# A change to a kernel

A Trainium2 kernel in Tile. Each change is traced through the code before it is run; then its result is given, and at the end why.

## The inputs

From the reference program:

~~~python
D_MODEL = 1024
BATCH = 1
SEQ = 512
DEPTH = 1
ATTN_HEADS = 8
ATTN_KV_HEADS = 2
ATTN_HEAD_DIM = 128
IDX_HEADS = 4
IDX_HEAD_DIM = 64
TOPK_MAX = 256
Q_BLOCK = 128
ROPE_THETA = 500000.0
ROPE_FRACTION = 4
SSD_EXPAND = 2
SSD_D_INNER = SSD_EXPAND * D_MODEL
SSD_HEAD_DIM = 64
SSD_HEADS = SSD_D_INNER // SSD_HEAD_DIM
SSD_GROUPS = 4
SSD_STATE = 128
SSD_CONV = 4
SSD_CHUNK = 128
SSD_CONV_CH = SSD_D_INNER + 2 * SSD_GROUPS * SSD_STATE
MEM_LEN = 256
MEM_HEADS = 4
MEM_HEAD_DIM = D_MODEL // MEM_HEADS
PEER_HEADS = 8
PEER_N_KEYS = 128
PEER_N_EXPERTS = PEER_N_KEYS * PEER_N_KEYS
PEER_KEY_DIM = 128
PEER_TOPK = 16
PEER_TOKEN_BLOCK = 128
N_BRANCHES = 2
EPS = 1e-6
IN_SPLIT_SIZES = (
    ATTN_HEADS * ATTN_HEAD_DIM,
    ATTN_KV_HEADS * ATTN_HEAD_DIM,
    ATTN_KV_HEADS * ATTN_HEAD_DIM,
    IDX_HEADS * IDX_HEAD_DIM,
    IDX_HEAD_DIM,
    IDX_HEADS,
    SSD_D_INNER,
    SSD_CONV_CH,
    SSD_HEADS,
    N_BRANCHES * D_MODEL,
)
DEPTH_2 = 2
DIFF_HEADS = 4
def setup_inputs(seed=0):
    out = dict(first_inputs(seed))
    for name, value in second_inputs(seed + 1).items():
        if name != "x":
            out[name + "_2"] = value
    for name, value in third_inputs(seed + 2).items():
        if name != "x":
            out[name + "_3"] = value
    return out
def setup_inputs(seed=0):
    import zlib
    import numpy as np
    out = dict(_drawn_inputs(seed))
    spreads = {}
    factors = {}
    for name, (base, spread) in spreads.items():
        noise = np.random.default_rng([zlib.crc32(name.encode()), seed]).standard_normal(out[name].shape)
        drawn = base * np.exp(spread * noise) if base else spread * noise
        out[name] = __import__('jax').numpy.asarray(drawn.astype(out[name].dtype))
    for name, factor in factors.items():
        out[name] = (out[name] * factor).astype(out[name].dtype)
    return out
~~~

## The kernel

This version passes the check below. Parts that the changes do not touch are left out, as marked.

~~~python
import math
from contextlib import ExitStack, contextmanager
import numpy as np
import concourse.bass as bass
import concourse.tile as tile
from concourse import mybir
F32 = mybir.dt.float32
F32R = mybir.dt.float32r
BF16 = mybir.dt.bfloat16
I32 = mybir.dt.int32
U32 = mybir.dt.uint32
AF = mybir.ActivationFunctionType
# ... lines 13 to 17 left out
T = 512
NT = 4
D = 1024
# ... lines 21 to 67 left out
def pack(I):
# ... lines 69 to 80 left out
    g["w_z"] = tpack(z, 512)
# ... lines 82 to 90 left out
    g["w_gates"] = fpack(w[:, 7012:])
    g["w_attn_branch"] = fpack(a["w_attn_branch"][0])
    ws = a["w_ssd_branch"][0].reshape(4, 512, 1024)
    g["w_ssd_branch"] = np.stack([
# ... lines 95 to 144 left out
    g["ln3"] = np.concatenate([a[f"ln{i}_{s}_3"] for i in (1, 2, 3) for s in ("g", "b")], axis=0)
    g.update(make_consts())
    return {k: np.ascontiguousarray(v) for k, v in g.items()}
class Build:
    def __init__(self, tc, A, out, ctx):
        self.tc, self.nc, self.A, self.out, self.ctx = tc, tc.nc, A, out, ctx
        p = lambda name, bufs, **k: ctx.enter_context(tc.tile_pool(name=name, bufs=bufs, **k))
# ... lines 152 to 168 left out
    def pools(self, **kw):
        with ExitStack() as st:
            ps = {}
            for name, spec in kw.items():
                bufs, side = spec if isinstance(spec, tuple) else (spec, None)
                k = {"side": side} if side else {}
                ps[name] = st.enter_context(
                    self.tc.tile_pool(name=name, bufs=bufs, reuse_waits="tile", **k))
            yield [ps[n] for n in kw] if len(ps) > 1 else ps[next(iter(kw))]
    def banks(self, **kinds):
        self.ps_open.close()
        self.kinds = kinds
        self.ps_pool = self.ps_open.enter_context(
            self.tc.tile_pool(name="ps", bufs=8, space=PSUM, reuse_waits="tile"))
    def psum(self, kind="pl"):
        return self.ps_pool.tile([128, 512], F32, name=kind, tag=kind, bufs=self.kinds[kind])
    def sm(self, n, tag, dt=F32):
        return self.small.tile([128, n], dt, name=tag, tag=tag)
    def pair(self, pool, shape, tag):
        return (pool.tile(shape, F32R, name=tag + "h", tag=tag + "h"),
                pool.tile(shape, F32R, name=tag + "l", tag=tag + "l"))
    def split(self, h, l, src):
        self.nc.scalar.activation(h, src, AF.Copy)
        self.nc.vector.tensor_sub(l, src, h.bitcast(F32))
    def wload(self, src, k, n):
        raw = self.raw.tile([128, 1024], F32, name="wr", tag="wr")
        rv = raw[:, :k * n].rearrange("p (k n) -> p k n", k=k)
        self.nc.sync.dma_start(rv, src)
        h, l = self.pair(self.wsp, [128, 1024], "w")
        self.split(h[:, :k * n], l[:, :k * n], raw[:, :k * n])
        return (h[:, :k * n].rearrange("p (k n) -> p k n", k=k),
                l[:, :k * n].rearrange("p (k n) -> p k n", k=k))
    def mm3(self, ps, a, b, start, stop):
        mm = self.nc.tensor.matmul
        mm(ps, a[0], b[0], start=start, stop=False)
        mm(ps, a[0], b[1], start=False, stop=False)
        mm(ps, a[1], b[0], start=False, stop=stop)
    def mm1(self, ps, a, b, start=True, stop=True):
        self.nc.tensor.matmul(ps, a, b, start=start, stop=stop)
    def g_lin_f(self, x, kt, wd, tiles, evac, n=512, c0=0):
        for i in tiles:
            w = self.wload(wd[i], kt, 128)
            ps = self.psum()
            m = 2 if self.fresh > 0 and n == 512 else 1
            self.fresh -= 1
            for j in range(0, n, n // m):
                c = slice(c0 + j, c0 + j + n // m)
                for k in range(kt):
                    self.mm3(ps[:, j:j + n // m], (w[0][:, k], w[1][:, k]), (x[0][:, k, c], x[1][:, k, c]),
                             k == 0, k == kt - 1)
            evac(i, ps[:, :n])
            yield
    def g_lin_t(self, x, kt, wd, blocks, nw, evac, tts=range(NT), xk=0):
        for i in blocks:
            ws = [self.wload(wd[i, j], 2, nw) for j in range(kt // 2)]
            for t in tts:
                ps = self.psum()
                for k in range(kt):
                    w = ws[k // 2]
                    c = slice(t * 128, t * 128 + 128)
                    self.mm3(ps[:, :nw], (x[0][:, xk + k, c], x[1][:, xk + k, c]),
                             (w[0][:, k % 2], w[1][:, k % 2]), k == 0, k == kt - 1)
                evac(i, t, ps[:, :nw])
                yield
    def lin_f(self, *a, **k):
        for _ in self.g_lin_f(*a, **k):
            pass
    def lin_t(self, *a, **k):
        for _ in self.g_lin_t(*a, **k):
            pass
    def weave(self, main, fill, per):
        due = 0.0
        for _ in main:
            due += per
            while due >= 1.0:
                due -= 1.0
                next(fill, None)
        for _ in fill:
            pass
# ... lines 248 to 251 left out
    def xa(self):
        return self.pair(self.xap, [128, 8, 512], "xa")
# ... lines 254 to 256 left out
    def transposes(self, srcs, rows=128):
        ps = self.psum("pt")
        for i, s in enumerate(srcs):
            self.nc.tensor.transpose(ps[:rows, i * 128:(i + 1) * 128], s, self.ident)
        return ps[:rows, :len(srcs) * 128]
# ... lines 262 to 289 left out
    def layer_norm(self, src, dst, g, b, eps=1e-5):
        nc = self.nc
        st = self.small.tile([128, 2, 6], F32, name="bn", tag="bn")
        for i in range(2):
            nc.vector.bn_stats(st[:, i], src[:, i * 512:(i + 1) * 512])
        mv = self.sm(2, "mv")
        nc.vector.bn_aggr(mv, st)
# ... lines 297 to 299 left out
    def softmax(self, p, lg, scale, normalize=True):
# ... lines 301 to 303 left out
        nc.vector.tensor_scalar(m, m, -scale, None, op0=ALU.mult)
        nc.scalar.activation(p, lg, AF.Exp, bias=m, scale=scale, accum_out=s)
# ... lines 306 to 318 left out
    def ffn(self, x, name, evac):
        nc, A = self.nc, self.A
        g, u, d = A["ffn_g" + name], A["ffn_u" + name], A["ffn_d" + name]
        with self.pools(ffp=2, fft=3) as (fp, ft):
            for lo, n in [(0, 2)] + [(j, 4) for j in range(2, 22, 4)]:
                f = self.pair(fp, [128, 4, 512], "f")
                for i in range(n):
                    sg = ft.tile([128, 512], F32, name="sg")
                    pr = ft.tile([128, 512], F32, name="pr")
                    self.lin_f(x, 8, g, [lo + i], lambda _, ps: nc.scalar.activation(sg, ps, AF.Silu))
                    self.lin_f(x, 8, u, [lo + i], lambda _, ps: nc.vector.tensor_mul(pr, sg, ps))
                    self.split(f[0][:, i], f[1][:, i], pr)
                last = lo + n == 22
                ws = [[self.wload(d[h, lo // 2 + j], 2, 512) for j in range(n // 2)] for h in range(2)]
                order = [(t, h) for h in range(2) for t in range(NT)]
                for t, h in sorted(order) if last else order:
                    ps = self.psum()
                    c = slice(t * 128, t * 128 + 128)
                    for k in range(n):
                        w = ws[h][k // 2]
                        self.mm3(ps, (f[0][:, k, c], f[1][:, k, c]), (w[0][:, k % 2], w[1][:, k % 2]),
                                 k == 0, k == n - 1)
                    evac(t, h, lo == 0, last, ps)
    def t5_tiles(self, pool):
        nc, A = self.nc, self.A
        out = []
        with self.pools(t5=2) as tp:
# ... lines 346 to 351 left out
            for h in range(4):
                ps = self.psum()
# ... lines 354 to 360 left out
                out.append(b)
# ... lines 362 to 364 left out
    def diff_mix(self, x, mix, bias, c31):
        nc, A = self.nc, self.A
        with self.pools(da=1, dw=1, dq=2, ds=6, dt=2) as (da, dw, dq, ds, dtp):
# ... lines 368 to 385 left out
            def heads(h):
                q, k = self.pair(dq, [128, 512], "dq"), self.pair(dq, [128, 512], "dk")
                qk[h] = q, k
                yield from self.g_lin_f(x, 8, w, [h], lambda _, ps: self.split(q[0], q[1], ps))
                yield from self.g_lin_f(x, 8, w, [4 + h], lambda _, ps: self.split(k[0], k[1], ps))
            def gated_conv(i):
                z = dw.tile([128, 512], F32, name="gcz")
                y = dw.tile([128, 512], F32, name="gcy")
                yield from self.g_lin_f(x, 8, w, [12 + i], lambda _, ps: nc.scalar.activation(z, ps, AF.Copy))
                yield from self.g_lin_f(x, 8, w, [16 + i], lambda _, ps: nc.vector.tensor_mul(z, z, ps))
# ... lines 396 to 399 left out
                yield from self.g_lin_f(x, 8, w, [8 + i], lambda _, ps: nc.vector.tensor_mul(y, y, ps))
                self.split(mix[0][:, 4 + i], mix[1][:, 4 + i], y)
            def attention(h):
                q, k = qk.pop(h)
                a = dq.tile([128, 4, 128], F32, name="ao")
                for qb in range(NT):
# ... lines 406 to 408 left out
                    for m in range(2):
                        r = slice(64 * m, 64 * m + 64)
                        l = self.psum("pa")
                        w1 = max(n, 256)
                        self.mm3(l[:, :w1], (q[0][r, c], q[1][r, c]), (k[0][r, :w1], k[1][r, :w1]), True, True)
# ... lines 414 to 419 left out
                        ps.append((lg, self.softmax(lg[:, :n], lg[:, :n], 1.0, normalize=False)))
                    (p0, (s0, r0)), (p1, (_, r1)) = ps
# ... lines 422 to 424 left out
                    nc.scalar.activation(pt[:, :n], self.transposes([p0[:, s * 128:s * 128 + 128] for s in range(qb + 1)]), AF.Copy)
                    o = self.psum("po")
                    for s in range(qb + 1):
                        sc, hc = slice(s * 128, s * 128 + 128), slice(h * 128, h * 128 + 128)
                        self.mm1(o[:, :128], pt[:, sc], v[:, s, hc], s == 0, s == qb)
                    nc.scalar.activation(a[:, qb], o[:, :128], AF.Copy, scale=r0)
                    yield
# ... lines 432 to 439 left out
            self.lin_t(x, 8, A["w_even_v"], [0], 512, lambda _, t, ps: nc.scalar.activation(v[:, t], ps, AF.Copy))
            for _ in heads(0):
                pass
            def fill():
                for h in range(4):
                    if h < 3:
                        yield from heads(h + 1)
                    yield from gated_conv(h)
            def main():
                for h in range(4):
                    yield from attention(h)
            self.weave(main(), fill(), 1.34)
    def second_block(self, x):
        nc, A = self.nc, self.A
# ... lines 454 to 460 left out
        for layer in range(2):
# ... lines 462 to 465 left out
            xa = self.xa()
            self.rms_f(nrm, x, gain(4 * layer), xa)
# ... lines 468 to 470 left out
            with self.pools(mixp=1) as mp:
                if layer == 0:
                    mix = self.pair(mp, [128, 8, 512], "mix")
                    self.diff_mix(xa, mix, *bias)
                    wo = A["w_out_even"]
                else:
                    mix = self.sgu_mix(xa, gp)
                    wo = A["w_out_odd"]
                with self.pools(fo=1) as fo:
                    g = gain(4 * layer + 1)
                    f = fo.tile([128, 4, D], F32, name="f")
                    def evac(i, t, ps):
                        nc.scalar.activation(f[:, t, i * 512:(i + 1) * 512], ps, AF.Copy)
# ... lines 484 to 487 left out
            xa = self.xa()
            with self.pools(accp=1) as ap:
                self.rms_f(nrm, x, gain(4 * layer + 2), xa)
                g = gain(4 * layer + 3)
                acc = ap.tile([128, 4, D], F32, name="acc")
                def evac(t, h, first, last, ps):
                    o = acc[:, t, h * 512:(h + 1) * 512]
# ... lines 495 to 498 left out
                    if last and h == 1:
                        self.post_rms(nrm, acc[:, t], g, x, t)
                self.ffn(xa, str(layer), evac)
        whole.close()
    def sgu_mix(self, x, gp):
        nc, A = self.nc, self.A
        with self.pools(sg=1, sw=2) as (sg, sw):
            u = sg.tile([128, 4, D], F32, name="u")
            v = sg.tile([128, 4, D], F32, name="v")
            vp = self.pair(sg, [128, 4, D], "vp")
# ... lines 509 to 513 left out
            wp = self.pair(sg, [128, 8, 128], "swp")
# ... lines 515 to 517 left out
            def ev(i, t, ps):
                nc.scalar.activation(v[:, t, (i - 2) * 512:(i - 1) * 512], ps, AF.Gelu)
                if i == 3:
                    self.layer_norm(v[:, t], v[:, t], lg, lb)
                    self.split(vp[0][:, t], vp[1][:, t], v[:, t])
            def eu(i, t, ps):
                nc.scalar.activation(u[:, t, i * 512:(i + 1) * 512], ps, AF.Gelu)
            self.lin_t(x, 8, A["w_odd"], [2, 3], 512, ev)
            self.lin_t(x, 8, A["w_odd"], [0, 1], 512, eu)
            mix = self.xa()
            for g in range(8):
                c = slice(g * 128, g * 128 + 128)
                ps = self.psum()
                pv = ps.rearrange("p (n c) -> p n c", n=4)
                self.mm3(pv, (wp[0][:, g], wp[1][:, g]), (vp[0][:, :, c], vp[1][:, :, c]), True, True)
# ... lines 533 to 536 left out
                for n in range(4):
                    nc.scalar.activation(h[:, n], mt[:, n], AF.Copy)
                    nc.vector.tensor_sub(l[:, n], mt[:, n], h[:, n].bitcast(F32))
        return mix
    def g_branch(self, pool, gd, wb, out, done):
        nc = self.nc
        for i in range(0, 8, 2):
            w = self.wload(wb[i // 2].rearrange("p a k n -> p (a k) n"), 8, 128)
            for j in range(2):
                s = pool.tile([128, 512], F32, name="fo")
                nc.sync.dma_start(s, gd[i + j])
                ps = self.psum()
                for k in range(4):
                    self.mm3(ps, (w[0][:, 4 * j + k], w[1][:, 4 * j + k]), (out[0][:, k], out[1][:, k]), k == 0, k == 3)
                nc.vector.tensor_mul(s, s, ps)
                done(i + j, s)
                yield
    def g_gates(self, x, pool, wd, tiles, gd):
        def ev(i, ps):
            o = pool.tile([128, 512], F32, name="fo")
            self.nc.scalar.activation(o, ps, AF.Sigmoid)
            self.nc.sync.dma_start(gd[i], o)
        yield from self.g_lin_f(x, 8, wd, tiles, ev)
    def dilated(self, x, out, gates):
        nc, A = self.nc, self.A
        sc = 128.0 ** -0.5
        with self.pools(dc=1, dq=2, dl=3) as (dc, dq, dl):
# ... lines 564 to 568 left out
            def heads(h):
                q0, k0 = self.pair(dq, [128, 512], "q0"), self.pair(dq, [128, 512], "k0")
# ... lines 571 to 573 left out
                for i, (p0, p12) in enumerate(((q0, q12), (k0, k12))):
                    yield from self.g_lin_f(x, 8, A["w_dil_qk"], [6 * h + 3 * i], lambda _, ps: self.split(p0[0], p0[1], ps))
                    for g in range(2):
                        yield from self.g_lin_f(x, 8, A["w_dil_qk"], [6 * h + 3 * i + 1 + g],
                                                lambda _, ps: nc.scalar.activation(p12[:, g], ps, AF.Copy))
                yield from self.g_lin_t(x, 8, A["w_dil_v"], [h], 384, lambda _, t, ps: nc.scalar.activation(v[:, t], ps, AF.Copy))
            def attention(h):
                q0, k0, q12, k12, v = qkv.pop(h)
                slope = 2.0 ** (-8.0 * (h + 1) / 12.0)
                for r in range(NT):
                    c = slice(r * 128, r * 128 + 128)
                    a, b = self.psum("pa"), self.psum("pa")
                    self.mm3(a, (q0[0][:, c], q0[1][:, c]), k0, True, True)
                    for g in range(2):
                        self.mm1(b[:, g * 128:g * 128 + 128], q12[:, g, c], k12[:, g, c])
# ... lines 589 to 593 left out
                    nc.scalar.activation(pt[:, :512], self.transposes([lg[:, s * 128:s * 128 + 128] for s in range(4)]), AF.Copy)
                    nc.scalar.activation(pt[:, 512:], self.transposes([lg[:, s * 128:s * 128 + 128] for s in (4, 5)]), AF.Copy)
                    o = self.psum("po")
                    for s in range(6):
                        vt = v[:, s, :128] if s < 4 else v[:, r, (s - 3) * 128:(s - 2) * 128]
                        self.mm1(o[:, :128], vt, pt[:, s * 128:s * 128 + 128], s == 0, s == 5)
                    self.split(out[0][:, h, c], out[1][:, h, c], o[:, :128])
                    yield
            for _ in heads(0):
                pass
            for h in range(4):
                self.weave(attention(h), heads(h + 1) if h < 3 else gates, 10 / 4 if h < 3 else 2)
    def mla(self, x, out, fill):
        nc, A = self.nc, self.A
        with self.pools(ma=1, mb=2) as (ma, mb), ExitStack() as st:
# ... lines 609 to 611 left out
            cf = self.pair(ma, [128, 4, 512], "cf")
            kr = ma.tile([128, 4, 32], F32, name="kr")
            ot = ma.tile([128, 4, 512], F32, name="mot")
            with self.pools(mc=1, md=2) as (mc, md):
                g = self.bcast(mc, A["mla_norm"], 512, "mlag")
                ct = mc.tile([128, 4, 544], F32, name="ct")
                def ev(i, t, ps):
                    nc.scalar.activation(ct[:, t, i * 272:(i + 1) * 272], ps, AF.Copy)
                    if i == 0:
                        return
                    y = md.tile([128, 512], F32, name="cn")
                    for b in range(2):
                        c = slice(256 * b, 256 * b + 256)
                        r = self.rstd(self.sumsq(y[:, c], ct[:, t, c]), 256, 1e-5)
                        nc.vector.scalar_tensor_tensor(y[:, c], ct[:, t, c], r, g[:, c], op0=ALU.mult, op1=ALU.mult)
                    self.to_f(y, cf, t, nk=4)
                    nc.vector.tensor_copy(kr[:, t], ct[:, t, 512:544])
                    self.rope(mb, kr[:, t:t + 1], 1, 16, cs[:, 0, t], cs[:, 1, t], "rk")
                self.lin_t(x, 8, A["w_mla_in"], [0, 1], 272, ev)
            sc = 96.0 ** -0.5
            mt, mu, mp = st.enter_context(self.pools(mt=1, mu=2, mp=4))
            def main():
                for hb in range(2):
# ... lines 635 to 637 left out
                    def evq(i, t, ps):
                        nc.scalar.activation(q[:, t], ps.rearrange("p (h e) -> p h e", h=4), AF.Copy)
                        self.rope(mb, q[:, t, :, 64:], 4, 16, cs[:, 0, t], cs[:, 1, t], "rq")
                    def evk(i, t, ps):
                        pv = ps.rearrange("p (h e) -> p h e", h=4)
                        nc.scalar.activation(k[:, t, :, :64], pv[:, :, :64], AF.Copy)
                        nc.vector.tensor_copy(k[:, t, :, 64:], kr[:, t:t + 1].to_broadcast([128, 4, 32]))
                        nc.vector.tensor_copy(v[:, t], pv[:, :, 64:])
                    self.lin_t(cf, 2, A["w_uq"], [hb], 384, evq)
                    self.lin_t(cf, 2, A["w_ukv"], [hb], 512, evk, xk=2)
                    for h in range(4):
                        qk = []
                        for nm, s in (("mqt", q), ("mkt", k)):
                            p = self.pair(mu, [96, 512], nm)
                            self.split(p[0], p[1], self.transposes([s[:, t, h] for t in range(NT)], 96))
                            qk.append(p)
                        qt, kt = qk
                        for t in range(NT):
                            c = slice(t * 128, t * 128 + 128)
                            ps = self.psum("pa")
                            self.mm3(ps, (qt[0][:, c], qt[1][:, c]), kt, True, True)
                            p = mp.tile([128, 512], F32, name="mp")
                            _, r = self.softmax(p, ps, sc, normalize=False)
                            pt = mp.tile([128, 512], F32, name="mpt")
                            nc.scalar.activation(pt, self.transposes([p[:, s * 128:s * 128 + 128] for s in range(4)]), AF.Copy)
                            o = self.psum("po")
                            for s in range(4):
                                self.mm1(o[:, :64], pt[:, s * 128:s * 128 + 128], v[:, s, h], s == 0, s == 3)
                            hh = 4 * hb + h
                            nc.vector.tensor_scalar(ot[:, t, hh * 64:hh * 64 + 64], o[:, :64], r, None, op0=ALU.mult)
                            yield
            self.weave(main(), fill, 0.5)
            for t in range(NT):
                self.to_f(ot[:, t], out, t, nk=4)
    def mem_side(self, pool, src, wk, nk, wv, nv, g=None):
        nc = self.nc
        kt = self.pair(pool, [128, nk, 256], "memk")
        v = self.pair(pool, [128, 2, 512 * nv], "memv")
        with self.pools(msa=1, msb=2) as (ma, mb):
            mf = self.pair(ma, [128, 8, 256], "memf")
# ... lines 678 to 690 left out
    def mem_attention(self, q, kt, v, out, heads, tiles, scale):
        nc = self.nc
        with self.pools(pta=2, ptb=6) as (pa, pb):
            for h in range(heads):
                pt = self.pair(pa, [128, 2, 512], "mempt")
                for t in range(NT):
                    c = slice(t * 128, t * 128 + 128)
                    ps = self.psum("pa")
                    for i in range(tiles):
                        j = h * tiles + i
                        self.mm3(ps[:, :256], (q[0][:, j, c], q[1][:, j, c]), (kt[0][:, j], kt[1][:, j]), i == 0, i == tiles - 1)
                    p = pb.tile([128, 256], F32, name="memp")
                    self.softmax(p, ps[:, :256], scale)
                    tr = self.transposes([p[:, :128], p[:, 128:]])
                    self.split(pt[0][:, :, c], pt[1][:, :, c], tr.rearrange("p (s t) -> p s t", s=2))
                    yield
                for i in range(tiles):
                    j = h * tiles + i
                    o = self.psum("po")
                    vc = slice(j * 128, j * 128 + 128)
                    for s in range(2):
                        self.mm3(o, (v[0][:, s, vc], v[1][:, s, vc]), (pt[0][:, s], pt[1][:, s]), s == 0, s == 1)
                    self.split(out[0][:, j], out[1][:, j], o)
    def third_block(self, x):
        nc, A = self.nc, self.A
        alpha = 2.0 ** 0.25
        def half_ffn(name):
            xa = self.xa()
            for t in range(NT):
                self.to_f(x[:, t], xa, t)
# ... lines 721 to 724 left out
            self.ffn(xa, name, evac)
# ... lines 726 to 729 left out
        with self.pools(gain=1) as gp:
            half_ffn("2")
            xa = self.xa()
            ln = norm(0, gp)
            for t in range(NT):
                ln(t)
                self.to_f(x[:, t], xa, t)
                nc.vector.tensor_scalar(x[:, t], x[:, t], alpha, None, op0=ALU.mult)
        gd, md = self.dtile([24, 128, T]), self.dtile([2, 8, 128, T])
        wg = A["w_gates3"]
        with self.pools(fl3=4) as fl, ExitStack() as rst:
            def keep(b):
                return lambda i, s: nc.sync.dma_start(md[b, i], s)
            with self.pools(bro=1) as bo:
                out = self.pair(bo, [128, 4, 512], "bro")
                self.dilated(xa, out, self.g_gates(xa, fl, wg, range(8, 16), gd))
                for _ in self.g_branch(fl, gd[8:16], A["w_br_dil"], out, keep(0)):
                    pass
            with self.pools(bro=1) as bo:
                out = self.pair(bo, [128, 4, 512], "bro")
                self.mla(xa, out, self.g_gates(xa, fl, wg, list(range(8)) + list(range(16, 24)), gd))
                out3 = self.pair(rst.enter_context(self.pools(fq=(1, "right"))), [128, 4, 512], "out3")
                with self.pools(mm=1) as mp:
                    kt, v = self.mem_side(mp, A["mem_3"], A["w_mem_k"], 4, A["w_mem_v"], 1)
                    q = self.pair(mp, [128, 4, 512], "memq")
                    self.lin_f(xa, 8, A["w_memq"], range(4), lambda i, ps: self.split(q[0][:, i], q[1][:, i], ps))
                    self.weave(self.mem_attention(q, kt, v, out3, 4, 1, 128.0 ** -0.5),
                               self.g_branch(fl, gd[:8], A["w_br_mla"], out, keep(1)), 0.5)
            m = self.xa()
            def last(i, s):
                for b in range(2):
                    t = fl.tile([128, 512], F32, name="fo")
# ... lines 762 to 764 left out
            for _ in self.g_branch(fl, gd[16:], A["w_br_mem"], out3, last):
                pass
# ... lines 767 to 782 left out
    def rope_tables(self, pool):
        nc, A = self.nc, self.A
# ... lines 785 to 795 left out
        for nm, quarter in (("sin", 0.0), ("cos", 0.25)):
# ... lines 797 to 813 left out
            out.append(r)
        return out
    def dsa(self, x, ad):
        nc, A = self.nc, self.A
        sc = 128.0 ** -0.5
        with self.pools(sa=1, sb=2, sd=4) as (sa, sb, sd):
# ... lines 820 to 825 left out
            def ev(i, t, ps):
                if i < 2:
                    nc.scalar.activation(qk[:, t, i * 512:(i + 1) * 512], ps, AF.Copy)
                    self.rope(sa, qk[:, t, i * 512:(i + 1) * 512].rearrange("p (h e) -> p h e", e=128), 4, 16,
                              cos[:, t, :16], sin[:, t, :16], "rq")
                    return
                nc.scalar.activation(qk[:, t, 1024:], ps[:, :256], AF.Copy)
                nc.scalar.activation(v[:, t], ps[:, 256:], AF.Copy)
                self.rope(sa, qk[:, t, 1024:].rearrange("p (h e) -> p h e", e=128), 2, 16,
                          cos[:, t, :16], sin[:, t, :16], "rk")
            def evi(i, t, ps):
                nc.scalar.activation(ix[:, t, :320], ps[:, :320], AF.Copy)
# ... lines 838 to 843 left out
            ik = self.pair(sa, [128, 512], "ikt")
# ... lines 845 to 847 left out
            for qb in range(1, NT):
                n = (qb + 1) * 128
                iq = self.pair(sb, [128, 2, 128], "iqt")
                self.split(iq[0], iq[1], self.transposes([ix[:, qb, :128], ix[:, qb, 128:256]]).rearrange("p (k t) -> p k t", k=2))
                s = sa.tile([128, n], F32, name=f"score{qb}")
                for h in range(4):
                    r = slice(64 * (h % 2), 64 * (h % 2) + 64)
                    ps = self.psum("pa")
                    self.mm3(ps[:, :n], (iq[0][r, h // 2], iq[1][r, h // 2]), (ik[0][r, :n], ik[1][r, :n]), True, True)
                    e = sd.tile([128, 512], F32, name="rel")
                    nc.scalar.activation(e[:, :n], ps[:, :n], AF.Relu, scale=0.125)
# ... lines 859 to 864 left out
                scores.append(s)
                yield
            lin = self.g_lin_t(x, 8, A["w_qkv"], [2, 0, 1], 512, ev)
            for s in scores:
                for i in range(16):
# ... lines 870 to 872 left out
                    if i % 4 == 3:
                        next(lin, None)
                        yield
                nc.vector.tensor_scalar(s, s, -1.0e38, NEG, op0=ALU.is_gt, op1=ALU.mult)
                masks.append(s)
            for _ in lin:
                pass
            kt = self.pair(sa, [128, 2, 512], "kt")
# ... lines 881 to 883 left out
            for qb in range(NT):
                n = (qb + 1) * 128
                for g in range(2):
                    qt = self.pair(sb, [128, 4, 128], "qt")
                    self.split(qt[0], qt[1],
                               self.transposes([qk[:, qb, (4 * g + j) * 128:(4 * g + j + 1) * 128] for j in range(4)])
                               .rearrange("p (k t) -> p k t", k=4))
                    o = self.psum("po")
                    vc = slice(g * 128, g * 128 + 128)
                    for j in range(4):
                        ps = self.psum("pa")
                        w1 = max(n, 256)
                        self.mm3(ps[:, :w1], (qt[0][:, j], qt[1][:, j]), (kt[0][:, g, :w1], kt[1][:, g, :w1]), True, True)
                        p = sd.tile([128, 512], F32, name="rel")
                        nc.vector.tensor_add(p[:, :n], masks[qb], ps[:, :n])
                        self.softmax(p[:, :n], p[:, :n], sc)
                        pt = sd.tile([128, 512], F32, name="spt")
                        nc.scalar.activation(pt[:, :n], self.transposes([p[:, s * 128:s * 128 + 128] for s in range(qb + 1)]), AF.Copy)
                        for s in range(qb + 1):
                            self.mm1(o[:, j * 128:j * 128 + 128], v[:, s, vc], pt[:, s * 128:s * 128 + 128], s == 0, s == qb)
                        yield
                    ao = sb.tile([128, 512], F32, name="ao")
                    nc.scalar.activation(ao, o, AF.Copy)
                    nc.sync.dma_start(ad[4 * g:4 * g + 4, :, qb * 128:n].rearrange("h p t -> p h t"),
                                      ao.rearrange("p (h t) -> p h t", h=4))
    def mix_inputs(self, x, pool, xbcd, zd):
# ... lines 910 to 921 stand in the diff
            for s in (1, 2, 3):
                nc.vector.scalar_tensor_tensor(y[:, s:], ps[:, :512 - s], cv[:, i, 3 - s:4 - s], y[:, s:],
                                               op0=ALU.mult, op1=ALU.add)
# ... lines 925 to 931 stand in the diff
        e, d, u, p = t
        nc.scalar.activation(e, x, AF.Abs)
        nc.scalar.activation(e, e, AF.Exp, scale=-1.0)
        nc.vector.tensor_scalar(d, e, 2.0, None, op0=ALU.add)
        nc.vector.reciprocal(d, d)
        nc.vector.tensor_mul(u, e, d)
        nc.vector.tensor_mul(d, u, u)
        nc.vector.tensor_scalar(p, d, 1.0 / 17.0, None, op0=ALU.mult)
        for k in (15, 13, 11, 9, 7, 5, 3):
            nc.vector.scalar_tensor_tensor(p, p, 1.0 / k, d, op0=ALU.add, op1=ALU.mult)
# ... lines 942 to 950 stand in the diff
            dsk = self.bcast(ea, A["d_skip"], 32, "dskip")
            bc4 = lambda v: v[:, None, :].to_broadcast([128, 4, 32])
            nc.vector.tensor_add(dt, dt, bc4(db))
            self.softplus(ea, dt, [128, 4, 32])
            nc.scalar.activation(al, al, AF.Exp)
            adt = ea.tile([128, 4, 32], F32, name="adt")
            nc.vector.scalar_tensor_tensor(adt, dt, -1.0, bc4(al), op0=ALU.mult, op1=ALU.mult)
            ps = self.psum("pa")
            for c in range(4):
                nc.tensor.matmul(ps[:, c * 32:c * 32 + 32], self.triu, adt[:, c], start=True, stop=True)
            acs = ea.tile([128, 4, 32], F32, name="acs")
            nc.vector.tensor_copy(acs, ps[:, :128].rearrange("p (c h) -> p c h", c=4))
            eac = ea.tile([128, 4, 32], F32, name="eac")
            nc.scalar.activation(eac, acs, AF.Exp)
            at = ea.tile([32, 512], F32, name="acst")
            nc.vector.tensor_copy(at, self.transposes([acs[:, c] for c in range(4)], 32))
            ad = self.dtile([32, 512])
# ... lines 968 to 991 stand in the diff
                nc.vector.tensor_sub(dec, acs[:, c, h8, None].to_broadcast([128, 8, 128]), ab)
                nc.scalar.activation(dec, dec, AF.Relu)
                nc.scalar.activation(dec, dec, AF.Exp, scale=-1.0)
                nc.vector.tensor_mul(dec, dec, cb[:, None, :].to_broadcast([128, 8, 128]))
                xd = eb.tile([128, 8, 64], F32, name="xdt")
                nc.vector.tensor_mul(xd, xt, hb(dt[:, c, h8]))
                y = eb.tile([128, 8, 64], F32, name="y")
                nc.gpsimd.tensor_mul(y, xt, hb(dsk[:, h8]))
                sc = cd = None
                if c < 3:
                    te = self.sm(8, "te")
                    nc.vector.tensor_sub(te, ab[:, :, 127], acs[:, c, h8])
                    nc.scalar.activation(te, te, AF.Exp)
# ... lines 1005 to 1011 stand in the diff
                    nc.scalar.activation(sc, ps.rearrange("p (h e) -> p h e", h=8), AF.Copy)
                    if c:
# ... lines 1014 to 1019 stand in the diff
                if n < 15:
                    prepare(*steps[n + 1])
                cf, z, xt, dec, xd, y, sc, cd = ready.pop((g, c))
# ... lines 1023 to 1036 stand in the diff
                    st = sc
                elif c < 3:
                    nc.gpsimd.tensor_mul(st, st, hb(cd))
                    nc.vector.tensor_add(sc, sc, st)
                    st = sc
                yv = y.rearrange("p h e -> p (h e)")
                nc.gpsimd.tensor_mul(yv, yv, z)
# ... lines 1044 to 1062 stand in the diff
    def first_mix(self):
        nc, A = self.nc, self.A
        xa = self.xa()
        with self.pools(nrm=2, ng=1) as (nrm, ng):
            g = self.bcast(ng, A["norm_mix_g"], D, "g")
            xi = ng.tile([128, 4, D], F32, name="xi")
            for t in range(NT):
                nc.sync.dma_start(xi[:, t], A["x"][t * 128:t * 128 + 128])
            self.rms_f(nrm, xi, g, xa)
        xbcd, zd, gd = self.dtile([24, 128, T]), self.dtile([4, 4, 128, 512]), self.dtile([16, 128, T])
        ad = self.dtile([8, 128, T])
        with ExitStack() as lst:
            dp, fl = lst.enter_context(self.pools(dtp=1, fl=4))
            self.dtr = dp.tile([128, 4, 32], F32, name="dtr")
# ... lines 1077 to 1083 stand in the diff
            rb = rb.tile([128, T], F32, name="rb")
            nc.sync.dma_start(rb, rd.partition_broadcast(128))
            at = self.xa()
            for k in range(8):
                r = fl.tile([128, 512], F32, name="fo")
                nc.sync.dma_start(r, ad[k])
                self.split(at[0][:, k], at[1][:, k], r)
            mp = self.pair(mpool, [128, 8, 512], "mp1")
            def ev(i, ps):
                s, u = (fl.tile([128, 512], F32, name="fo") for _ in range(2))
                nc.sync.dma_start(s, gd[8 + i])
                nc.sync.dma_start(u, gd[i])
                nc.gpsimd.tensor_mul(s, s, rb)
                nc.gpsimd.tensor_mul(s, s, acc[:, i])
                nc.vector.tensor_mul(u, u, ps)
                nc.vector.tensor_add(s, s, u)
                self.split(mp[0][:, i], mp[1][:, i], s)
            self.lin_f(at, 8, A["w_attn_branch"], range(8), ev)
            x = self.ctx.enter_context(self.pools(xp=(1, "right"))).tile([128, 4, D], F32, name="x")
            for t in range(NT):
# ... lines 1104 to 1107 left out
        return self.ctx.enter_context(self.pools(xp=1)).tile([128, 4, D], F32, name="x")
# ... lines 1109 to 1113 left out
    def cross(self, x):
        nc, A = self.nc, self.A
        with self.pools(cr=1) as cr:
            kt, v = self.mem_side(cr, A["mem"], A["w_cross_k"], 8, A["w_cross_v"], 2, A["norm_mem_g"])
            xa = self.xa()
            with self.pools(nrm=2, ng=1) as (nrm, ng):
                g = self.bcast(ng, A["norm_cross_g"], D, "g")
                self.rms_f(nrm, x, g, xa)
            q = self.pair(cr, [128, 8, 512], "cq")
            self.lin_f(xa, 8, A["w_cross_q"], range(8), lambda i, ps: self.split(q[0][:, i], q[1][:, i], ps))
            out = self.xa()
            for _ in self.mem_attention(q, kt, v, out, 4, 2, 256.0 ** -0.5):
                pass
            self.lin_t(out, 8, A["w_cross_out"], [0, 1], 512, self.residual(x))
    def peer(self, x):
        nc, A = self.nc, self.A
        n, split, kept = T - 128, 72, 20
        act = self.dtile([split - kept, 128, n])
        gd = self.dtile([n // 16, 128, 128, 16])
        xa = self.xa()
        def up(e, a):
            self.lin_f(xa, 8, A["peer_u"], [e], lambda _, ps: nc.scalar.activation(a, ps, AF.Gelu), n=n, c0=128)
        with self.pools(pr=1, gr=3) as (pr, gr):
            xr = pr.tile([128, D], F32, name="xr")
            with self.pools(nrm=2, ng=1) as (nrm, ng):
                g = self.bcast(ng, A["norm_ffn_g"], D, "g")
                self.rms_f(nrm, x, g, xa, keep={0: xr})
            sel = {k: pr.tile([128, 128], d, name=f"sel_{k}") for k, d in (("g", F32), ("e", I32), ("w", F32))}
            cache = pr.tile([128, kept, n], F32, name="cache")
            with self.pools(pk=1) as pk:
# ... lines 1144 to 1146 left out
                with self.pools(tk=2) as tk:
# ... lines 1148 to 1150 left out
                    self.peer_scores(xa, vals, idx, tk)
                with self.pools(uo=3) as uo:
                    fill = self.peer_select(vals, idx, iob, gd, sel)
                    for e in range(split):
# ... lines 1155 to 1158 left out
                        for _ in range(3):
                            next(fill, None)
                    for _ in fill:
                        pass
            sparse = self.peer_gathered(x, xr, sel, gr)
            self.banks(pl=2, pv=6)
            acc = [self.psum("pv") for _ in range(6)]
            with self.pools(vg=2, va=2, vw=3) as (vg, va, vw):
                gts, ats, ws = {}, {}, {}
                def first(e):
                    if e % 8 == 0:
                        gts[0] = vg.tile([128, n // 16, 8, 16], F32, name="gt")
                        nc.sync.dma_start(gts[0], gd[:, :, e:e + 8].rearrange("c b a t -> b c a t"))
# ... lines 1172 to 1180 left out
                    ws[e] = self.pair(vw, [128, n], "pw")
                    self.split(*ws[e], a)
                def second(i, e):
                    w = ws.pop(e)
                    v = self.wload(A["peer_v"][e][:, None, :], 1, 1024)
                    for t in range(3):
                        for h in range(2):
                            c, hc = slice(t * 128, t * 128 + 128), slice(h * 512, h * 512 + 512)
                            self.mm3(acc[2 * t + h], (w[0][:, c], w[1][:, c]), (v[0][:, 0, hc], v[1][:, 0, hc]), i == 0, i == 127)
                order = list(range(split, 128)) + list(range(split))
                for i in range(128 + 2):
# ... lines 1192 to 1195 left out
                    for _ in range(2):
                        next(sparse, None)
                for _ in sparse:
                    pass
            for t in range(3):
                for h in range(2):
                    o = x[:, t + 1, h * 512:h * 512 + 512]
                    nc.vector.tensor_add(o, o, acc[2 * t + h])
        self.banks(pl=3, pa=2, po=1, pt=2)
    def peer_gathered(self, x, xr, sel, gr, ahead=2):
        nc, A = self.nc, self.A
# ... lines 1207 to 1213 left out
        def rows(table):
            q = [row(table, k) for k in range(ahead)]
            for k in range(128):
                if k + ahead < 128:
                    q.append(row(table, k + ahead))
                yield k, q.pop(0)
        for k, r in rows(A["peer_ur"]):
            nc.vector.scalar_tensor_tensor(r, r, 1.0, xr, op0=ALU.mult, op1=ALU.mult, accum_out=w[:, k:k + 1])
            yield
        nc.scalar.activation(w, w, AF.Gelu)
        nc.vector.tensor_mul(w, w, sel["g"])
        for k, r in rows(A["peer_v"].rearrange("a b d -> (a b) d")):
            nc.vector.scalar_tensor_tensor(x[:, 0], r, w[:, k:k + 1], x[:, 0], op0=ALU.mult, op1=ALU.add)
            yield
    def peer_scores(self, x, vals, idx, pool):
        nc, A = self.nc, self.A
        for half in range(2):
            keys = pool.tile([128, 8, 128], F32, name="keys")
            nc.sync.dma_start(keys, A["keys"][half])
            for j in range(8):
                i = 8 * half + j
                q = pool.tile([128, T], F32, name="pq")
                self.lin_f(x, 8, A["w_peer_q"], [i], lambda _, ps: nc.scalar.activation(q, ps, AF.Copy))
                ps = self.psum("pa")
                for t in range(NT):
                    c = slice(t * 128, t * 128 + 128)
                    self.mm1(ps[:, c], q[:, c], keys[:, j])
                s = pool.tile([128, NT, 128], F32, name="psc")
                nc.scalar.activation(s, ps.rearrange("p (t k) -> p t k", t=NT), AF.Copy)
# ... lines 1243 to 1251 left out
    def peer_select(self, vals, idx, iob, gd, sel):
        nc = self.nc
        with self.pools(pa=1, pb=2, pg=2, oh=3) as (pa, pb, pg, po):
# ... lines 1255 to 1257 left out
            for t in (1, 2, 3, 0):
                sc = pa.tile([128, 8, 16], F32, name="sc")
                ci = pa.tile([128, 8, 16], U32, name="ci")
                for h in range(8):
# ... lines 1262 to 1265 left out
                    yield
# ... lines 1267 to 1277 left out
                for k in range(2):
# ... lines 1279 to 1283 left out
                    yield
                    e = pa.tile([128, 128], F32, name=f"e{k}")
                    for q in range(2):
# ... lines 1287 to 1291 left out
                        yield
# ... lines 1293 to 1295 left out
                        yield
                    es.append(e)
                if t == 0:
# ... lines 1299 to 1301 left out
                    continue
# ... lines 1303 to 1306 left out
                yield
                for u in range(8 * t - 8, 8 * t):
                    gs = pg.tile([128, 128, 16], F32, name="gs")
                    for v in range(0, 16, 4):
# ... lines 1311 to 1317 left out
                        ps = self.psum("pa")
                        for j in range(4):
                            self.mm1(ps[:, j * 128:j * 128 + 128], ob[:, j], oa[:, j])
                        nc.scalar.activation(gs[:, :, v:v + 4], ps.rearrange("p (t a) -> p a t", t=4), AF.Copy)
                        yield
                    nc.sync.dma_start(gd[u], gs)
    def first_block(self):
        nc, A = self.nc, self.A
# ... lines 1326 to 1328 left out
        with self.pools(nrm=2, ng=1) as (nrm, ng):
# ... lines 1330 to 1334 left out
def body(tc, A, out, stages=(1, 2, 3)):
# ... lines 1336 to 1351 left out
def kernel(**inputs):
    import concourse.bacc as _bacc
    import concourse.tile as _tile
    from concourse.bass_utils import run_bass_kernel_spmd as _run
# ... lines 1356 to 1363 left out
~~~

## The check

Each version is built for the chip and then run in the instruction-level simulator with its race detector on. The run must end, and the outputs must be finite and agree with the reference within bounds. A version can fail by a data race, a semaphore race, a deadlock, NaN or inf, wrong values, a read of memory that it has not written, or a refusal by the build. The simulator fills memory that was never written with NaN and refuses most reads of bytes that still belong to an earlier tile. Tile gives a tile its slot at its first write; tiles of one tag take their slots in the order in which the code first writes them, while other ready work may be reordered; a deadlock over slots is found when the kernel is built.

## Change 1, to the kernel above

~~~diff
--- before.py
+++ after.py
@@ -910,12 +910,6 @@
         nc, A = self.nc, self.A
         cv = pool.tile([128, 24, 5], F32, name="convw", bufs=1)
         nc.sync.dma_start(cv, A["conv"])
-        def store(f, d):
-            def ev(*a):
-                o = pool.tile([128, 512], F32, name="fo")
-                nc.scalar.activation(o, a[-1], f)
-                nc.sync.dma_start(d(*a[:-1]), o)
-            return ev
         def conv(i, ps):
             y = pool.tile([128, 512], F32, name="fo")
             nc.scalar.activation(y, ps, AF.Identity, scale=cv[:, i, 3:4], bias=cv[:, i, 4:5])
@@ -925,7 +919,13 @@
             nc.scalar.activation(y, y, AF.Silu)
             nc.sync.dma_start(xbcd[i], y)
         yield from self.g_lin_f(x, 8, A["w_xbc"], range(24), conv)
-        yield from self.g_lin_t(x, 8, A["w_z"], range(4), 512, store(AF.Silu, lambda g, t: zd[g, t]))
+        yield from self.z_block(x, pool, zd, 0)
+    def z_block(self, x, pool, zd, g):
+        def ev(g, t, ps):
+            o = pool.tile([128, 512], F32, name="fo")
+            self.nc.scalar.activation(o, ps, AF.Silu)
+            self.nc.sync.dma_start(zd[g, t], o)
+        yield from self.g_lin_t(x, 8, self.A["w_z"], [g], 512, ev)
     def softplus(self, pool, x, shape):
         nc = self.nc
         t = [pool.tile(shape, F32, name=f"sp{i}") for i in range(4)]
@@ -942,9 +942,9 @@
         nc.vector.scalar_tensor_tensor(p, p, 1.0, u, op0=ALU.add, op1=ALU.mult)
         nc.vector.tensor_scalar(e, x, 0.0, None, op0=ALU.max)
         nc.vector.scalar_tensor_tensor(x, p, 2.0, e, op0=ALU.mult, op1=ALU.add)
-    def ssd(self, acc, xbcd, zd, scale):
-        nc, A = self.nc, self.A
-        with self.pools(ea=1, eb=2) as (ea, eb):
+    def ssd(self, acc, xbcd, zd, scale, fill):
+        nc, A = self.nc, self.A
+        with self.pools(ea=1, eb=2, ey=2) as (ea, eb, ey):
             dt = self.dtr
             db = self.bcast(ea, A["dt_bias"], 32, "dtb")
             al = self.bcast(ea, A["a_log"], 32, "alog")
@@ -968,24 +968,20 @@
             nc.sync.dma_start(ad, at)
             ssq = ea.tile([128, 4, 4], F32, name="ssq")
             hb = lambda v: v[:, :, None].to_broadcast([128, 8, 64])
-            group, ready = {}, {}
+            ready = {}
             def prepare(g, c):
                 h8, cc = slice(g * 8, g * 8 + 8), slice(c * 128, c * 128 + 128)
-                if c == 0:
-                    xf = eb.tile([128, 6, 512], F32, name="xsf")
-                    for j in range(6):
-                        nc.sync.dma_start(xf[:, j], xbcd[6 * g + j])
-                    group[g] = xf
-                xf = group[g]
+                xf = eb.tile([128, 6, 128], F32, name="xsf", bufs=3)
+                nc.sync.dma_start(xf, xbcd[6 * g:6 * g + 6, :, cc].rearrange("j p t -> p j t"))
                 bf, cf = xf[:, 4], xf[:, 5]
                 z = eb.tile([128, 512], F32, name="z")
                 nc.sync.dma_start(z, zd[g, c])
                 ab = eb.tile([128, 8, 128], F32, name="acsb")
                 nc.sync.dma_start(ab, ad[h8, cc].partition_broadcast(128))
                 xt = eb.tile([128, 8, 64], F32, name="xst")
-                nc.scalar.activation(xt, self.transposes([xf[:, j, cc] for j in range(4)]).rearrange("p (h e) -> p h e", h=8), AF.Copy)
+                nc.scalar.activation(xt, self.transposes([xf[:, j] for j in range(4)]).rearrange("p (h e) -> p h e", h=8), AF.Copy)
                 ps = self.psum("pa")
-                self.mm1(ps[:, :128], bf[:, cc], cf[:, cc])
+                self.mm1(ps[:, :128], bf, cf)
                 cb = eb.tile([128, 128], F32, name="cb")
                 nc.vector.tensor_mul(cb, self.triu, ps[:, :128])
                 dec = eb.tile([128, 8, 128], F32, name="dec")
@@ -1005,7 +1001,7 @@
                     xe = ea.tile([128, 8, 64], F32, name="xe")
                     nc.gpsimd.tensor_mul(xe, xd, hb(te))
                     bt = ea.tile([128, 128], F32, name="bt")
-                    nc.scalar.activation(bt, self.transposes([bf[:, cc]]), AF.Copy)
+                    nc.scalar.activation(bt, self.transposes([bf]), AF.Copy)
                     ps = self.psum("pa")
                     self.mm1(ps, bt, xe.rearrange("p h e -> p (h e)"))
                     sc = eb.tile([128, 8, 64], F32, name="sc")
@@ -1014,6 +1010,17 @@
                         cd = self.sm(8, "cd")
                         nc.scalar.activation(cd, ab[:, :, 127], AF.Exp)
                 ready[g, c] = cf, z, xt, dec, xd, y, sc, cd
+            def branch(g, yp):
+                for i in range(0, 8, 2):
+                    w = self.wload(A["w_ssd_branch"][g, i // 2].rearrange("p a k n -> p (a k) n"), 8, 128)
+                    for j in range(2):
+                        ps = self.psum()
+                        for k in range(4):
+                            self.mm3(ps, (w[0][:, 4 * j + k], w[1][:, 4 * j + k]), (yp[0][:, k], yp[1][:, k]), k == 0, k == 3)
+                        if g == 0:
+                            nc.vector.tensor_copy(acc[:, i + j], ps)
+                        else:
+                            nc.vector.tensor_add(acc[:, i + j], acc[:, i + j], ps)
             steps = [(g, c) for g in range(4) for c in range(4)]
             prepare(0, 0)
             for n, (g, c) in enumerate(steps):
@@ -1023,14 +1030,14 @@
                 h8, cc = slice(g * 8, g * 8 + 8), slice(c * 128, c * 128 + 128)
                 if c == 0:
                     ng = self.bcast(ea, A["ssd_norm_g"][:, g * 512:(g + 1) * 512], 512, "ssdg")
-                    yp = self.pair(ea, [128, 4, 512], "yp")
+                    yp = self.pair(ey, [128, 4, 512], "yp")
                 yd = self.psum("po")
                 for h in range(8):
                     self.mm1(yd[:, h * 64:h * 64 + 64], dec[:, h], xd[:, h])
                 nc.vector.tensor_add(y, y, yd.rearrange("p (h e) -> p h e", h=8))
                 if c:
                     yo = self.psum("pa")
-                    self.mm1(yo, cf[:, cc], st.rearrange("p h e -> p (h e)"))
+                    self.mm1(yo, cf, st.rearrange("p h e -> p (h e)"))
                     nc.vector.tensor_mul(xt, yo.rearrange("p (h e) -> p h e", h=8), hb(eac[:, c, h8]))
                     nc.vector.tensor_add(y, y, xt)
                 if c == 0:
@@ -1044,19 +1051,7 @@
                 self.sumsq(ea.tile([128, 512], BF16, name="junk"), yv, ssq[:, c, g:g + 1])
                 nc.gpsimd.tensor_mul(yv, yv, ng)
                 self.to_f(yv, yp, c, nk=4)
-                yield
-                if c < 3:
-                    continue
-                for i in range(0, 8, 2):
-                    w = self.wload(A["w_ssd_branch"][g, i // 2].rearrange("p a k n -> p (a k) n"), 8, 128)
-                    for j in range(2):
-                        ps = self.psum()
-                        for k in range(4):
-                            self.mm3(ps, (w[0][:, 4 * j + k], w[1][:, 4 * j + k]), (yp[0][:, k], yp[1][:, k]), k == 0, k == 3)
-                        if g == 0:
-                            nc.vector.tensor_copy(acc[:, i + j], ps)
-                        else:
-                            nc.vector.tensor_add(acc[:, i + j], acc[:, i + j], ps)
+                fill(g, c, lambda g=g, yp=yp: branch(g, yp))
             s4 = self.sm(4, "ss4")
             nc.vector.tensor_reduce(s4, ssq, axis=AX.X, op=ALU.add)
             nc.vector.tensor_copy(scale, self.rstd(s4, 2048, 1e-6, 4))
@@ -1077,7 +1072,20 @@
             rs = dp.tile([128, 4], F32, name="rs")
             self.weave(self.dsa(xa, ad), self.mix_inputs(xa, fl, xbcd, zd), 40 / 46)
             acc = lst.enter_context(self.pools(acc1=1)).tile([128, 8, 512], F32, name="acc1")
-            self.weave(self.ssd(acc, xbcd, zd, rs), self.g_gates(xa, fl, A["w_gates"], range(16), gd), 1.0)
+            gates = self.g_gates(xa, fl, A["w_gates"], range(16), gd)
+            late, ahead = [], {(0, 0): 1, (0, 3): 2, (1, 3): 3}
+            def fill(g, c, branch):
+                if c == 0 and late:
+                    late.pop()()
+                if c == 3:
+                    late.append(branch)
+                    if g == 3:
+                        late.pop()()
+                for _ in self.z_block(xa, fl, zd, ahead.pop((g, c))) if (g, c) in ahead else ():
+                    pass
+                if c in (1, 2):
+                    next(gates, None), next(gates, None)
+            self.ssd(acc, xbcd, zd, rs, fill)
             rd = self.dtile([T])
             nc.sync.dma_start(rd.rearrange("(c p) -> p c", p=128), rs)
             rb, mpool = lst.enter_context(self.pools(g2=1, mp1=1))
~~~

### Trace

1. The hunks in order.
 - `mix_inputs`: `store` goes. Four woven z blocks become one `self.z_block(x, pool, zd, 0)`. The new method `z_block` uses tag `fo`, one PSUM `pl` bank per token tile, and DRAM `zd[g, t]`.
 - `ssd`: gains the argument `fill` and the pool `ey=2`.
 - `prepare`: `xsf` changes from [128, 6, 512] once per group to [128, 6, 128] once per chunk with `bufs=3`, loaded by one DMA. `bf` and `cf` lose their `cc` index in the score matmul.
 - The `bt` transpose takes `bf`.
 - `branch(g, yp)` is a closure over the old branch loop.
 - `yp` moves to `ey`, and `yo` uses `cf`.
 - The `yield` and the inline branch go, and `fill(g, c, ...)` arrives.
 - `first_mix`: the weave becomes a direct call with a `fill` that issues late branches, z blocks 1 to 3 and the gates.

2. Does `ssd` still run when called plainly? A leftover `yield` would make the call build a generator and do nothing. Its body is printed whole across the kernel and the hunks, and the only `yield` was the removed one. `prepare` and `branch` have none. `self.ssd(acc, xbcd, zd, rs, fill)` therefore executes.

3. Is `zd[g, c]` written before `prepare(g, c)` reads it? `prepare(*steps[n + 1])` is called at the head of step n.
 - Group 0: block 0 comes from `mix_inputs`, exhausted in `weave` before `ssd` starts.
 - Group 1: first read is `prepare(1, 0)` at the head of (0,3), n=3. `ahead[(0, 0)] = 1` ran at the end of step n=0.
 - Group 2: first read is at the head of (1,3), n=7. `(0, 3): 2` ran at the end of n=3.
 - Group 3: first read is at the head of (2,3), n=11. `(1, 3): 3` ran at the end of n=7.

 Each z block is exhausted by its `for`. All four stores `dma_start(zd[g, t], o)` therefore precede the load in trace order, and Tile orders the DRAM tile's write and read with a semaphore. The Trainium skill's DMA page says that queue placement does not order two DMAs; here the order comes from that tracked dependency. This closes.

4. Does `z_block` compute what `store` did? `g_lin_t` calls `evac(i, t, ps[:, :nw])` with i=g from `[g]`. The inner `ev(g, t, ps)` takes three arguments, applies `AF.Silu` over [128, 512] from PSUM to SBUF on ScalarE, and stores [128, 512] in `zd[g, t]`. The operands are legal for that engine, and the name `A` is reached through `self.A`.

5. Does the weave with `dsa` suffer from 28 fill items in place of 40? Items 1 to 28 come in the old order at the old rate: 24 conv tiles and then z block 0. Later `next(fill, None)` calls return None. The printed yields of `dsa` put the 25th fill item in the attention phase, after `for _ in lin: pass`, as before. No new overlap of two held weight sets appears.

6. Is the new `xsf` load correct? The source `xbcd[6g:6g+6, :, cc]` is [6, 128, 128], and `"j p t -> p j t"` gives [128, 6, 128], equal to the tile. The SBUF side takes its partitions from dim 0, and the last dim is contiguous, 512 bytes. `xbcd` has 24 rows, and g=3 takes rows 18 to 23. Old `xf[:, j, cc]` with j-th row `6 * g + j` equals new `xf[:, j]`. `bf`, `cf` and the four transposed slices are each [128, 128], so every matmul keeps its shape. Every byte of the tile is written by that DMA.

7. Are three `xsf` slots enough? At step n, chunk n's `cf` is held through `ready` for `yo`, and chunk n+1 is being prepared. For n=0 slots 0 and 1 are held; at n=1, chunk 2 takes slot 2; at n=2, chunk 3 needs a slot, and chunk 0's last read was in `prepare(0, 0)`, before step 0. At n=14, chunk 15 is loaded while only chunk 14 is still needed. Two are live at most in trace order.

8. Does the delayed branch read the right `yp`, and does holding it block a slot? `lambda g=g, yp=yp: branch(g, yp)` binds the current pair.
 - (0,3): branch 0 is appended.
 - (1,0): a second pair is allocated and chunk 0 written by `to_f`, then `late.pop()()` runs branch 0. Two pairs are live, against `ey=2`.
 - (2,0): the third pair needs pair 0's slot, whose last reader was issued at (1,0). Branch 1 then runs.
 - (3,0): the fourth takes pair 1's slot, released by branch 1 at (2,0). Branch 2 runs.
 - (3,3): branch 3 is appended and popped at once.

 No pair waits on an access issued after the allocation. With one buffer the second pair would have to wait for branch 0's reads of the first, but the pool has two.

9. Is `acc` complete and written before it is read? The branches run in order 0, 1, 2, 3. `if g == 0` does the copy, and each i+j from 0 to 7 is covered. The three later ones add. The read of `acc[:, i]` in `first_mix` comes after `ssd` returns. Each `yp` has all four chunks written before its branch: branch 0 runs after (0,3), and branch 3 after `to_f` of (3,3).

10. Are all 16 gate tiles stored? `if c in (1, 2)` calls `next` twice, so there are 4 per group and 16 in all. `g_lin_f` yields after each `evac`, so the 16th `next` has already issued `gd[15]`. The later `gd[8 + i]` and `gd[i]` reads are covered. No call is lost, since `fill` runs in all 16 steps.

11. Can the weight slots or PSUM tags deadlock? `z_block` holds four `wload` pairs and is drained inside one `fill`. The gate generator is paused only after its single weight tile and bank were consumed. `branch` holds one pair at a time. PSUM kinds stay `pl`, `pa`, `po`, `pt`, each evacuated before the next block. `xa` is read by z blocks up to (1,3) and by gates up to (3,2), both before `at = self.xa()`. The `fo` tiles are each consumed by their store. Nothing here waits on later code.

12. Space per partition: `yp` goes from 16 KiB to 32 KiB, and `xsf` from 2 × 12 = 24 KiB to 3 × 3 = 9 KiB. The net growth is 1 KiB. The sizes of the persistent pools are in left-out lines, so the total cannot be formed.

13. Weighing. No ordering, shape or slot fault appears. The riskiest new access is `prepare(1, 0)` reading `zd[1, 0]`, closed by `ahead` holding `(0, 0): 1` three steps earlier. The delayed `yp` is closed by `ey=2` with `late.pop()()` at c == 0. The residue is the 1 KiB of space. The forecast is a pass.

Verdict before the run: it passes the check (chance of passing: 88 in 100).

### Result

The version passed the check.

## Why change 1 passed

A near version produced NaN or inf:

~~~text
NonfiniteError: scratch2_181 has 65536 nan elements, 100%
~~~

From that version to this one:

~~~diff
--- before.py
+++ after.py
@@ -1074,5 +1074,5 @@
             acc = lst.enter_context(self.pools(acc1=1)).tile([128, 8, 512], F32, name="acc1")
             gates = self.g_gates(xa, fl, A["w_gates"], range(16), gd)
-            late = []
+            late, ahead = [], {(0, 0): 1, (0, 3): 2, (1, 3): 3}
             def fill(g, c, branch):
                 if c == 0 and late:
@@ -1082,7 +1082,6 @@
                     if g == 3:
                         late.pop()()
-                if g < 3 and c == (0 if g == 0 else 3):
-                    for _ in self.z_block(xa, fl, zd, g + 1):
-                        pass
+                for _ in self.z_block(xa, fl, zd, ahead.pop((g, c))) if (g, c) in ahead else ():
+                    pass
                 if c in (1, 2):
                     next(gates, None), next(gates, None)
~~~

The weak place is the z load: `nc.sync.dma_start(z, zd[g, c])` sits in `prepare`, which runs one step ahead. Group g's first z chunk is therefore read at the head of step (g-1, 3), before that step's `fill`. The line `late, ahead = [], {(0, 0): 1, (0, 3): 2, (1, 3): 3}` writes block 1 in step 0, block 2 in step 3 and block 3 in step 7. Their first reads come at the heads of steps 3, 7 and 11.

The near version used `c == (0 if g == 0 else 3)`. Block 1 was still written in step 0, but block 2 only in the `fill` of (1, 3). That follows `prepare(2, 0)` at the head of the same step; block 3 is likewise late at (2, 3). Those first loads read unwritten DRAM, which the simulator fills with NaN. The message names no load, but 65536 elements, 100% NaN, equals one [128, 512] chunk, so the pair is likely `zd[2, 0]` and its late store.

The deciding rule comes from the code and the checker's NaN fill: Tile orders a read after a write only if the write is traced first.

On a chip. No chip run of this version is shown, and a pass in the simulator leaves that open.

The trace in hindsight. The forecast was right. Step 3 decided it, placing all three blocks' writes before their first reads; the near failure confirms that this was the live risk. Step 13 named `prepare(1, 0)` as the riskiest access; the near version kept that entry and broke at the later blocks, which step 3 had also covered. Recounted: 28 woven items, 16 gate calls, 16 to 32 KiB for `yp`, 24 to 9 KiB for `xsf`, net growth 1 KiB. Steps 11 and 12 rested partly on left-out pool sizes; the pass settles, for the build and simulator, that space and slots suffice.

To carry over. When producer blocks are moved into a loop whose loads run one step ahead, compare each block's write step with the head of the step that prefetches its first chunk, for every block and not just the first.
